# Wider value matmuls in the first block's attention, with a padded view of V and its semaphore

A Trainium2 kernel in raw Bass, reviewed for correctness before it was run.

## The reference

~~~python
import math
import jax, jax.numpy as jnp
from jax import lax
import numpy as np
D_MODEL = 1024
BATCH = 1
SEQ = 1024
DEPTH = 1
ATTN_HEADS = 8
ATTN_KV_GROUPS = 2
HEAD_DIM = 64
IDX_HEADS = 4
IDX_DIM = 64
TOPK_MAX = 256
Q_BLOCK = 128
NUM_BUCKETS = 32
MAX_DISTANCE = 128
HGRN_HEADS = 4
HGRN_DIM = 128
HGRN_CHUNK = 64
CONV_W = 512
CONV_K = 3
D_FF = 4 * D_MODEL
ATTN_W = ATTN_HEADS * HEAD_DIM
KV_W = ATTN_KV_GROUPS * HEAD_DIM
HGRN_W = HGRN_HEADS * HGRN_DIM
N_BRANCH = 3
EPS = 1e-6
SPLITS = (ATTN_W, KV_W, KV_W,
          IDX_HEADS * IDX_DIM, IDX_DIM, IDX_HEADS,
          HGRN_W, HGRN_W, HGRN_W, HGRN_W,
          CONV_W, CONV_W, CONV_W,
          N_BRANCH * D_MODEL)
D_IN_PROJ = sum(SPLITS)
def _rmsnorm(x, g):
    xf = x.astype(jnp.float32)
    y = xf * lax.rsqrt(jnp.mean(xf * xf, axis=-1, keepdims=True) + EPS)
    return (y * g.astype(jnp.float32)).astype(x.dtype)
def _split_cols(p):
    offs, acc = [], 0
    for w in SPLITS[:-1]:
        acc += w
        offs.append(acc)
    return jnp.split(p, offs, axis=-1)
def _t5_bucket(dist):
    max_exact = NUM_BUCKETS // 2
    d = jnp.maximum(dist, 0)
    df = jnp.maximum(d, 1).astype(jnp.float32)
    large = max_exact + (jnp.log(df / max_exact) / math.log(MAX_DISTANCE / max_exact)
                         * (NUM_BUCKETS - max_exact)).astype(jnp.int32)
    large = jnp.minimum(large, NUM_BUCKETS - 1)
    return jnp.where(d < max_exact, d, large)
def _dsa_attention(q, k, v, qi, ki, wi, rel_bias):
    b, s = q.shape[0], q.shape[1]
    n_sel = min(TOPK_MAX, s // 4)
    nb = s // Q_BLOCK
    npg = ATTN_HEADS // ATTN_KV_GROUPS
    scale = HEAD_DIM ** -0.5
    wi = wi * (IDX_HEADS ** -0.5 * IDX_DIM ** -0.5)
    key_pos = jnp.arange(s)
    bidx = jnp.arange(b)[:, None, None]
    def blocks(a):
        return jnp.moveaxis(a.reshape((b, nb, Q_BLOCK) + a.shape[2:]), 1, 0)
    def one_block(args):
        blk, q_b, qi_b, wi_b = args
        t = blk * Q_BLOCK + jnp.arange(Q_BLOCK)
        sc = jax.nn.relu(jnp.einsum('bqhd,bsd->bqhs', qi_b, ki))
        sc = jnp.einsum('bqhs,bqh->bqs', sc, wi_b).astype(jnp.float32)
        causal = key_pos[None, :] <= t[:, None]
        sc = jnp.where(causal[None], sc, -jnp.inf)
        _, idx = lax.top_k(sc, n_sel)
        valid = idx <= t[None, :, None]
        k_sel = k[bidx, idx]
        v_sel = v[bidx, idx]
        qg = q_b.reshape(b, Q_BLOCK, ATTN_KV_GROUPS, npg, HEAD_DIM)
        logits = jnp.einsum('bqgnd,bqkgd->bqgnk', qg, k_sel).astype(jnp.float32) * scale
        bias = rel_bias[_t5_bucket(t[None, :, None] - idx)]
        bias = jnp.moveaxis(bias, -1, 2).reshape(b, Q_BLOCK, ATTN_KV_GROUPS, npg, n_sel)
        logits = jnp.where(valid[:, :, None, None, :], logits + bias.astype(jnp.float32), -jnp.inf)
        p = jax.nn.softmax(logits, axis=-1).astype(v.dtype)
        o = jnp.einsum('bqgnk,bqkgd->bqgnd', p, v_sel)
        return o.reshape(b, Q_BLOCK, ATTN_W)
    out = lax.map(one_block, (jnp.arange(nb), blocks(q), blocks(qi), blocks(wi)))
    return jnp.moveaxis(out, 0, 1).reshape(b, s, ATTN_W)
def _hgrn2(q, f_logit, i, lb):
    b, s = q.shape[0], q.shape[1]
    nc = s // HGRN_CHUNK
    f32 = jnp.float32
    z = f_logit.astype(f32)
    lb = lb.astype(f32).reshape(HGRN_HEADS, HGRN_DIM)
    log_f = jnp.logaddexp(jnp.log(lb), jnp.log1p(-lb) + jax.nn.log_sigmoid(z))
    kk = (1.0 - lb) * jax.nn.sigmoid(-z)
    def chunks(a):
        return a.reshape(b, nc, HGRN_CHUNK, HGRN_HEADS, HGRN_DIM).transpose(1, 0, 3, 2, 4)
    tri = jnp.tril(jnp.ones((HGRN_CHUNK, HGRN_CHUNK), dtype=bool))
    def step(state, inp):
        qc, kc, ic, gc = inp
        G = jnp.cumsum(gc, axis=2)
        diff = G[:, :, :, None, :] - G[:, :, None, :, :]
        decay = jnp.exp(jnp.where(tri[:, :, None], diff, -jnp.inf))
        attn = jnp.einsum('bhtd,bhsd,bhtsd->bhts', qc, kc, decay)
        o = attn @ ic + jnp.einsum('bhtd,bhdv->bhtv', qc * jnp.exp(G), state)
        g_last = G[:, :, -1:, :]
        state = (jnp.exp(g_last[:, :, 0, :, None]) * state
                 + jnp.einsum('bhsd,bhsv->bhdv', kc * jnp.exp(g_last - G), ic))
        return state, o
    s0 = jnp.zeros((b, HGRN_HEADS, HGRN_DIM, HGRN_DIM), f32)
    _, o = lax.scan(step, s0, (chunks(q.astype(f32)), chunks(kk), chunks(i.astype(f32)), chunks(log_f)))
    return o.transpose(1, 0, 3, 2, 4).reshape(b, s, HGRN_HEADS, HGRN_DIM)
def _short_conv(u, w):
    kern = w[:, None, :].astype(u.dtype)
    return lax.conv_general_dilated(u, kern, (1,), [(CONV_K - 1, 0)],
                                    dimension_numbers=('NWC', 'WIO', 'NWC'),
                                    feature_group_count=u.shape[-1])
def first_inputs(seed: int = 0) -> dict:
    key = jax.random.key(seed)
    ks = jax.random.split(key, 16)
    f32 = jnp.float32
    def nrm(k, shape, scale):
        return jax.random.normal(k, shape, f32) * scale
    def gain(k, shape):
        return 1.0 + 0.02 * jax.random.normal(k, shape, f32)
    return {
        'x': nrm(ks[0], (BATCH, SEQ, D_MODEL), 1.0),
        'rel_bias': nrm(ks[1], (NUM_BUCKETS, ATTN_HEADS), 0.5),
        'hgrn_lb': nrm(ks[2], (DEPTH, HGRN_W), 1.0),
        'ln_mix_g': gain(ks[3], (DEPTH, D_MODEL)),
        'w_in': nrm(ks[4], (DEPTH, D_MODEL, D_IN_PROJ), D_MODEL ** -0.5),
        'q_norm_g': gain(ks[5], (DEPTH, HEAD_DIM)),
        'k_norm_g': gain(ks[6], (DEPTH, HEAD_DIM)),
        'hgrn_norm_g': gain(ks[7], (DEPTH, HGRN_DIM)),
        'conv_w': nrm(ks[8], (DEPTH, CONV_K, CONV_W), CONV_K ** -0.5),
        'w_up_attn': nrm(ks[9], (DEPTH, ATTN_W, D_MODEL), ATTN_W ** -0.5),
        'w_up_hgrn': nrm(ks[10], (DEPTH, HGRN_W, D_MODEL), HGRN_W ** -0.5),
        'w_up_conv': nrm(ks[11], (DEPTH, CONV_W, D_MODEL), CONV_W ** -0.5),
        'w_out': nrm(ks[12], (DEPTH, D_MODEL, D_MODEL), D_MODEL ** -0.5),
        'ln_mlp_g': gain(ks[13], (DEPTH, D_MODEL)),
        'w_mlp_up': nrm(ks[14], (DEPTH, D_MODEL, D_FF), D_MODEL ** -0.5),
        'w_mlp_down': nrm(ks[15], (DEPTH, D_FF, D_MODEL), D_FF ** -0.5),
    }
def first_block(x, rel_bias, hgrn_lb, ln_mix_g, w_in, q_norm_g, k_norm_g, hgrn_norm_g,
              conv_w, w_up_attn, w_up_hgrn, w_up_conv, w_out, ln_mlp_g, w_mlp_up, w_mlp_down):
    b, s, _ = x.shape
    lb_all = jnp.cumsum(jax.nn.softmax(hgrn_lb.astype(jnp.float32), axis=0), axis=0)
    lb_all = lb_all - lb_all[0]
    for l in range(DEPTH):
        h = _rmsnorm(x, ln_mix_g[l])
        proj = h @ w_in[l]
        (aq, ak, av, iq, ik, iw, hq, hf, hi, hg, cb, cc, ch, gates) = _split_cols(proj)
        q = _rmsnorm(aq.reshape(b, s, ATTN_HEADS, HEAD_DIM), q_norm_g[l])
        k = _rmsnorm(ak.reshape(b, s, ATTN_KV_GROUPS, HEAD_DIM), k_norm_g[l])
        v = av.reshape(b, s, ATTN_KV_GROUPS, HEAD_DIM)
        y_attn = _dsa_attention(q, k, v, iq.reshape(b, s, IDX_HEADS, IDX_DIM), ik, iw, rel_bias)
        o = _hgrn2(hq.reshape(b, s, HGRN_HEADS, HGRN_DIM), hf.reshape(b, s, HGRN_HEADS, HGRN_DIM),
                   hi.reshape(b, s, HGRN_HEADS, HGRN_DIM), lb_all[l])
        y_hgrn = (_rmsnorm(o, hgrn_norm_g[l]).astype(x.dtype)
                  * jax.nn.silu(hg.reshape(b, s, HGRN_HEADS, HGRN_DIM))).reshape(b, s, HGRN_W)
        y_conv = cb * _short_conv(cc * ch, conv_w[l])
        g = jax.nn.sigmoid(gates.reshape(b, s, N_BRANCH, D_MODEL))
        mixed = (g[:, :, 0] * (y_attn @ w_up_attn[l])
                 + g[:, :, 1] * (y_hgrn @ w_up_hgrn[l])
                 + g[:, :, 2] * (y_conv @ w_up_conv[l]))
        x = x + mixed @ w_out[l]
        h = _rmsnorm(x, ln_mlp_g[l])
        x = x + jnp.square(jax.nn.relu(h @ w_mlp_up[l])) @ w_mlp_down[l]
    return x
MLA_HEADS = 4
QK_NOPE_DIM = 128
QK_ROPE_DIM = 64
QK_DIM = QK_NOPE_DIM + QK_ROPE_DIM
V_HEAD_DIM = 128
Q_LORA_RANK = 512
KV_LORA_RANK = 256
MLA_WIDTH = MLA_HEADS * V_HEAD_DIM
ROPE_THETA = 10000.0
POOL_WINDOWS = (2, 4, 8, 16)
POOL_GROUPS = len(POOL_WINDOWS)
POOL_WIDTH = D_MODEL - MLA_WIDTH
POOL_GROUP_DIM = POOL_WIDTH // POOL_GROUPS
MIX_WIDTH = MLA_WIDTH + POOL_WIDTH
IN_SPLITS = (Q_LORA_RANK, KV_LORA_RANK, QK_ROPE_DIM, MLA_WIDTH, POOL_WIDTH, POOL_WIDTH)
IN_WIDTH = sum(IN_SPLITS)
RMS_EPS = 1e-6
LN_EPS = 1e-5
def rms_norm(x, g):
    xf = x.astype(jnp.float32)
    inv = lax.rsqrt(jnp.mean(xf * xf, axis=-1, keepdims=True) + RMS_EPS)
    return (xf * inv).astype(x.dtype) * g
def layer_norm(x, g, b):
    xf = x.astype(jnp.float32)
    mu = jnp.mean(xf, axis=-1, keepdims=True)
    var = jnp.mean(jnp.square(xf - mu), axis=-1, keepdims=True)
    return ((xf - mu) * lax.rsqrt(var + LN_EPS)).astype(x.dtype) * g + b
def rope_cos_sin(positions, dtype):
    half = QK_ROPE_DIM // 2
    inv_freq = ROPE_THETA ** (-jnp.arange(half, dtype=jnp.float32) / half)
    ang = positions.astype(jnp.float32)[..., None] * inv_freq
    return jnp.cos(ang).astype(dtype), jnp.sin(ang).astype(dtype)
def apply_rope(t, cos, sin):
    t1, t2 = jnp.split(t, 2, axis=-1)
    return jnp.concatenate([t1 * cos - t2 * sin, t1 * sin + t2 * cos], axis=-1)
def mla_branch(x_q, x_kv, k_rope_raw, positions, q_norm_g, w_uq, kv_norm_g, w_ukv):
    B, S, _ = x_q.shape
    cos, sin = rope_cos_sin(positions, x_q.dtype)
    q = (rms_norm(x_q, q_norm_g) @ w_uq).reshape(B, S, MLA_HEADS, QK_DIM)
    q_nope, q_rope = q[..., :QK_NOPE_DIM], q[..., QK_NOPE_DIM:]
    q_rope = apply_rope(q_rope, cos[:, :, None, :], sin[:, :, None, :])
    kv = (rms_norm(x_kv, kv_norm_g) @ w_ukv).reshape(B, S, MLA_HEADS, QK_NOPE_DIM + V_HEAD_DIM)
    k_nope, v = kv[..., :QK_NOPE_DIM], kv[..., QK_NOPE_DIM:]
    k_rope = apply_rope(k_rope_raw, cos, sin)
    scale = QK_DIM ** -0.5
    nb = S // Q_BLOCK
    qn_b = q_nope.reshape(B, nb, Q_BLOCK, MLA_HEADS, QK_NOPE_DIM).transpose(1, 0, 2, 3, 4)
    qr_b = q_rope.reshape(B, nb, Q_BLOCK, MLA_HEADS, QK_ROPE_DIM).transpose(1, 0, 2, 3, 4)
    pos_b = positions.reshape(B, nb, Q_BLOCK).transpose(1, 0, 2)
    neg = jnp.finfo(jnp.float32).min
    def attend(args):
        qn, qr, pq = args
        s = (jnp.einsum('bqhd,bkhd->bhqk', qn, k_nope)
             + jnp.einsum('bqhr,bkr->bhqk', qr, k_rope)).astype(jnp.float32) * scale
        mask = pq[:, None, :, None] >= positions[:, None, None, :]
        p = jax.nn.softmax(jnp.where(mask, s, neg), axis=-1)
        return jnp.einsum('bhqk,bkhd->bqhd', p.astype(v.dtype), v)
    o = lax.map(attend, (qn_b, qr_b, pos_b))
    return o.transpose(1, 0, 2, 3, 4).reshape(B, S, MLA_WIDTH)
def pool_branch(u, pool_w, pool_scale):
    B, S, _ = u.shape
    uf = u.astype(jnp.float32).reshape(B, S, POOL_GROUPS, POOL_GROUP_DIM)
    cs = jnp.concatenate([jnp.zeros((B, 1, POOL_GROUPS, POOL_GROUP_DIM), jnp.float32),
                          jnp.cumsum(uf, axis=1)], axis=1)
    hi = jnp.arange(S) + 1
    means = []
    for g, w in enumerate(POOL_WINDOWS):
        lo = jnp.maximum(hi - w, 0)
        cnt = (hi - lo).astype(jnp.float32)[None, :, None]
        means.append((cs[:, hi, g] - cs[:, lo, g]) / cnt)
    pooled = jnp.stack(means, axis=2) - uf
    mixed = jnp.einsum('bsgc,gcd->bsgd', pooled.astype(u.dtype), pool_w)
    return mixed.reshape(B, S, POOL_WIDTH) * pool_scale
def second_inputs(seed: int = 0) -> dict:
    key = jax.random.key(seed)
    ks = jax.random.split(key, 12)
    beta = (8.0 * DEPTH) ** -0.25
    nrm = jax.random.normal
    return {
        "x": nrm(ks[0], (BATCH, SEQ, D_MODEL), jnp.float32),
        "positions": jnp.broadcast_to(jnp.arange(SEQ, dtype=jnp.int32), (BATCH, SEQ)),
        "w_in": nrm(ks[1], (D_MODEL, IN_WIDTH), jnp.float32) * D_MODEL ** -0.5,
        "q_norm_g": 1.0 + 0.05 * nrm(ks[2], (Q_LORA_RANK,), jnp.float32),
        "w_uq": nrm(ks[3], (Q_LORA_RANK, MLA_HEADS * QK_DIM), jnp.float32) * Q_LORA_RANK ** -0.5,
        "kv_norm_g": 1.0 + 0.05 * nrm(ks[4], (KV_LORA_RANK,), jnp.float32),
        "w_ukv": nrm(ks[5], (KV_LORA_RANK, MLA_HEADS * (QK_NOPE_DIM + V_HEAD_DIM)), jnp.float32) * KV_LORA_RANK ** -0.5,
        "pool_w": nrm(ks[6], (POOL_GROUPS, POOL_GROUP_DIM, POOL_GROUP_DIM), jnp.float32) * POOL_GROUP_DIM ** -0.5,
        "pool_scale": 1.0 + 0.1 * nrm(ks[7], (POOL_WIDTH,), jnp.float32),
        "w_out": nrm(ks[8], (MIX_WIDTH, D_MODEL), jnp.float32) * (MIX_WIDTH ** -0.5) * beta,
        "ln_g": 1.0 + 0.05 * nrm(ks[9], (DEPTH, D_MODEL), jnp.float32),
        "ln_b": 0.02 * nrm(ks[10], (DEPTH, D_MODEL), jnp.float32),
    }
def second_block(x, positions, w_in, q_norm_g, w_uq, kv_norm_g, w_ukv, pool_w, pool_scale, w_out, ln_g, ln_b):
    alpha = (2.0 * DEPTH) ** 0.25
    splits = [int(c) for c in np.cumsum(IN_SPLITS)[:-1]]
    for layer in range(DEPTH):
        h = x @ w_in
        x_q, x_kv, k_rope_raw, gate_a, u_pool, gate_b = jnp.split(h, splits, axis=-1)
        y_a = mla_branch(x_q, x_kv, k_rope_raw, positions, q_norm_g, w_uq, kv_norm_g, w_ukv) * jax.nn.silu(gate_a)
        y_b = pool_branch(u_pool, pool_w, pool_scale) * jax.nn.silu(gate_b)
        mix = jnp.concatenate([y_a, y_b], axis=-1) @ w_out
        x = layer_norm(alpha * x + mix, ln_g[layer], ln_b[layer])
    return x
def setup_inputs(seed=0):
    out = dict(first_inputs(seed))
    for name, value in second_inputs(seed + 1).items():
        if name != "x":
            out[name + "_2"] = value
    return out
def reference(
    x, rel_bias, hgrn_lb, ln_mix_g, w_in, q_norm_g, k_norm_g, hgrn_norm_g, conv_w, w_up_attn,
    w_up_hgrn, w_up_conv, w_out, ln_mlp_g, w_mlp_up, w_mlp_down, positions_2, w_in_2,
    q_norm_g_2, w_uq_2, kv_norm_g_2, w_ukv_2, pool_w_2, pool_scale_2, w_out_2, ln_g_2, ln_b_2,
):
    x = first_block(
        x, rel_bias, hgrn_lb, ln_mix_g, w_in, q_norm_g, k_norm_g, hgrn_norm_g, conv_w,
        w_up_attn, w_up_hgrn, w_up_conv, w_out, ln_mlp_g, w_mlp_up, w_mlp_down,
    )
    return second_block(
        x, positions_2, w_in_2, q_norm_g_2, w_uq_2, kv_norm_g_2, w_ukv_2, pool_w_2,
        pool_scale_2, w_out_2, ln_g_2, ln_b_2,
    )
_drawn_inputs = setup_inputs
def setup_inputs(seed=0):
    import zlib
    import numpy as np
    out = dict(_drawn_inputs(seed))
    spreads = {}
    factors = {'q_norm_g': 8.0,
     'k_norm_g': 8.0,
     'hgrn_norm_g': 8.0,
     'ln_mlp_g': 3.107,
     'q_norm_g_2': 8.0,
     'kv_norm_g_2': 8.0,
     'ln_b_2': 2.87}
    for name, (base, spread) in spreads.items():
        noise = np.random.default_rng([zlib.crc32(name.encode()), seed]).standard_normal(out[name].shape)
        drawn = base * np.exp(spread * noise) if base else spread * noise
        out[name] = __import__('jax').numpy.asarray(drawn.astype(out[name].dtype))
    for name, factor in factors.items():
        out[name] = (out[name] * factor).astype(out[name].dtype)
    return out
~~~

## The kernel before

This version passed the check below.

Parts that the change does not touch are left out, as marked.

~~~python
from contextlib import ExitStack
import numpy as np
import concourse.bass as bass
from concourse import mybir
F32 = mybir.dt.float32
F32R = mybir.dt.float32r
I32 = mybir.dt.int32
BF16 = mybir.dt.bfloat16
ACT = mybir.ActivationFunctionType
ALU = mybir.AluOpType
AX = mybir.AxisListType
P = 128
S = 1024
D = 1024
NT = D // P
NB = S // P
HALF = 512
EPS = 1e-6
LN_EPS = 1e-5
HEADS, HD, TOPK = 8, 64, 256
IDX_HEADS = 4
BUCKETS, MAX_DIST = 32, 128
HG_HEADS = 4
LEVELS = 7
CONV_T = 4
D_FF = 4096
MLA_HEADS = 4
POOL_WINDOWS = (2, 4, 8, 16)
ROPE_HALF = 32
NEG = -1.0e30
FILL = -1.0e38
PICKED = -3.0e38
TWO_PI = 2.0 * np.pi
MAGIC = 1.5 * 2.0 ** 23
N_QK, N_CONV, N_HG, N_GATE = 9, 12, 16, 24
N_IN = N_QK + N_CONV + N_HG + N_GATE
N_UP = 24
N_OUT = 8
N_GROUP = 4
N_MLP = 16 * N_GROUP
N_IN2 = 19
N_UQ = 6
N_UKV = 8
N_OUT2 = 16
FIRST = {}
# ... lines 46 to 50 left out
N_UNITS = _n
CST = {}
# ... lines 53 to 58 left out
N_CST = _c
# ... lines 60 to 91 left out
    swap = np.zeros((P, P), np.float32)
    for o in range(P):
        swap[o ^ ROPE_HALF, o] = 1.0 if o & ROPE_HALF else -1.0
    put("swap", swap)
    masks = np.zeros((P, LEVELS + 1, P), np.int32)
    for lv in range(LEVELS):
        m = 64 >> lv
        same = (i[:, None] // (2 * m)) == (i[None, :] // (2 * m))
        masks[:, lv, :] = same & ((i[:, None] // m) % 2 == 0) & ((i[None, :] // m) % 2 == 1)
    masks[:, LEVELS, :] = np.eye(P, dtype=np.int32)
    return c, masks.reshape(P, -1)
SMALL = {}
_c = 0
for _name, _w in (("ln_mix", 8), ("ln_mlp", 8), ("hg_norm", 1), ("q_norm", 1), ("k_norm", 1), ("conv", 12),
                  ("pool_scale", 4), ("q_norm_2", 4), ("kv_norm_2", 2), ("ln_g", 8), ("ln_b", 8)):
    SMALL[_name] = (_c, _w)
    _c += _w
N_SMALL = _c
N_ATT = NB * HEADS
def ahead(i):
    return i + 3 if i + 3 < N_ATT // 2 else max(N_ATT // 2 - 1, min(i + 1, N_ATT - 1))
def attention_uses(st, heads):
    uses, n = [("qk", st, 0)], NB * heads
    for i in range(n + 3):
        uses += [("qk", st, i + 1)] * (i + 1 < n)
        uses += [("yT", st, (i - 2) // heads - 1)] * (i >= 3 and (i - 2) % heads == 0)
    return uses
def gate_phase():
    order = [("G",)] * 4 + [("iT", 0)]
    for h in range(HG_HEADS):
        order += [("lv", h, 0), ("lv", h, 1)] + [("stat", "hg", h - 1)] * (h > 0) + [("G",)]
        order += [("lv", h, 2), ("lv", h, 3), ("G",), ("lv", h, 4), ("lv", h, 5), ("G",)]
        order += [("lv", h, 6), ("lv", h, 7), ("Ga",), ("kT", h), ("Gb",), ("dS", h), ("Ga",), ("o", h)]
        order += [("iT", h + 1)] * (h + 1 < HG_HEADS) + [("Gb",)]
    order += [("stat", "hg", HG_HEADS - 1)]
    assert sum(key[0] in ("G", "Gb") for key in order) == N_GATE
    return order
GATE_PHASE = gate_phase()
def misc_plan():
    uses = [("stat", "x"), "iwT"]
    uses += [("idx", b, h) for b in range(2, NB) for h in range(IDX_HEADS)]
    uses += ["vT", "bias"]
    uses += [("stat", "qk", j) for j in range(5)]
    uses += [key for key in GATE_PHASE if key[0] not in ("G", "Ga", "Gb")]
    uses += ["ss1"]
    uses += [("pool", g) for g in range(4)]
    uses += [("stat", "xq"), ("stat", "xkv"), ("swap", 0), ("swap", 1), ("swap", 2)]
    uses += [("v2T", h) for h in range(MLA_HEADS)]
    uses += attention_uses(1, MLA_HEADS)
    uses += [("shift", 0), ("shift", 1), ("mu", 0), ("m2", 0), ("mu", 1), ("m2", 1)]
    plan, ready, free = {}, [0, 0], [0, 0]
    for m, key in enumerate(uses):
        s = m % 2
        ready[s] += not (isinstance(key, tuple) and key[0] == "stat")
        plan[key] = (s, ready[s], free[s])
        free[s] += 1
    return plan
STATS = [("x", NT)] + [(("qk", j), 1) for j in range(5)] + [(("hg", h), 1) for h in range(HG_HEADS)]
STATS += [("xq", 4), ("xkv", 2)]
STAT_BASE, STAT_NO = {}, {}
_c = 0
for _i, (_k, _w) in enumerate(STATS):
    STAT_BASE[_k], STAT_NO[_k] = _c, _i
    _c += _w
def build(nc, t):
    with ExitStack() as ctx:
        BASE = 16512
        MISC = misc_plan()
        def sem(name):
            return ctx.enter_context(nc.semaphore(name))
        def at(name, kb, shape, dt=F32):
            return nc.alloc_sbuf_tensor_at(name, shape, dt, offset=BASE + int(kb * 1024))
        raw = at("raw", 0, [P, 2, 1024])
        w_hi = at("w_hi", 8, [P, 2, 1024], F32R)
        w_lo = at("w_lo", 16, [P, 2, 1024], F32R)
        actA = at("actA", 24, [P, 2, NT, S], F32R)
        X0 = at("X0", 88, [P, NT, S])
        att = at("att", 88, [P, N_QK, S])
        pen = at("pen", 124, [P, 4608])
        V1 = at("V1", 144, [P, NB, P])
        penB = at("penB", 149, [P, 4608], BF16)
        qkh = at("qkh", 100, [P, 5, S], F32R)
        qr4 = at("qr4", 203.5, [P, S])
        ik_up = at("ik_up", 154, [P, S])
        stage = at("stage", 158, [P, 4, S])
        sq = at("sq", 176, [P, 2, S])
        cst = at("cst", 184, [P, N_CST])
        small = at("small", 194.5, [P, N_SMALL])
        iw = at("iw", 195, [P, NB, IDX_HEADS])
        tiny = at("tiny", 195.125, [P, 32])
        top8 = at("top8", 195.25, [P, 8])
        rb = at("rb", 195.3125, [BUCKETS, HEADS])
        hmask = at("hmask", 195.5, [P, LEVELS + 1, P], I32)
        rstd = at("rstd", 199.5, [P, S])
        assert 184 * 1024 + N_CST * 4 <= 194.5 * 1024 and N_SMALL * 4 <= 512
        hq = at("hq", 88, [P, 4, S])
        hG = at("hG", 104, [P, S])
        hk = at("hk", 108, [P, S])
        hE = at("hE", 112, [P, 2, S])
        hW = at("hW", 120, [P, 2, S])
        hattn = at("hattn", 128, [P, NB, P])
        hiT = at("hiT", 132, [P, NB, P])
        hkT = at("hkT", 136, [P, NB, P])
        hS = at("hS", 140, [P, NB, P])
        hqG = at("hqG", 144, [P, S])
        hy = at("hy", 203.5, [P, S])
        cin = at("cin", 88, [P, 3 * CONV_T, S])
        cu = sq[:, 0, :]
        cy = at("cy", 136, [P, 3, S])
        qk_rstd = [att[:, j, :] for j in range(3)] + [att[:, 8, :], qr4[:, :]]
        kD = at("kD", 104, [P, 2, S], F32R)
        kL = at("kL", 112, [P, 2, S], F32R)
        qS = at("qS", 88, [P, 2, HEADS, P], F32R)
        toep = at("toep", 120, [P, HEADS, 256])
        pslot = at("pslot", 128, [P, 3, S])
        Pr = [at(f"Pr{i}", kb, [P, S]) for i, kb in enumerate((176, 180, 96, 100))]
        PT = [at("PT0", 195.5, [P, S]), at("PT1", 140, [P, S])]
        O1 = [at("O1_0", 174, [P, HALF]), at("O1_1", 199.5, [P, HALF])]
        yin = [at("yin0", 203.5, [P, HALF]), at("yin1", 205.5, [P, HALF])]
        low4 = tiny[:, 0:4]
        sums = tiny[:, 8:24]
        recips = tiny[:, 24:32]
        yT = at("yT", 158, [P, 4, S])
        ysp = at("ysp", 24, [P, 12, 2, S], F32R)
        gates = at("gates", 120, [P, 2, 3, S])
        prod = at("prod", 144, [P, 2, S])
        mixed = at("mixed", 152, [P, NT, S])
        xB = at("xB", 88, [P, NT, S])
        tmpn = at("tmpn", 158, [P, 2, S])
        actB = at("actB", 120, [P, 2, NT, S], F32R)
        mt = [at("mt0", 195.5, [P, S]), at("mt1", 203.5, [P, S])]
        sq2 = at("sq2", 80, [P, 2, S])
        u2 = at("u2", 24, [P, 4, S])
        gb = at("gb", 40, [P, 4, S])
        xq = at("xq", 56, [P, 4, S])
        xkv = at("xkv", 72, [P, 2, S])
        poolw = at("poolw", 195.5, [P, 4, P])
        kr = at("kr", 195.5, [P, S])
        posb = at("posb", 203.5, [P, S])
        posi = at("posi", 203.5, [P, S], I32)
        xqS = at("xqS", 120, [P, 2, 4, S], F32R)
        xkvS = at("xkvS", 152, [P, 2, 2, S], F32R)
        tmp2 = at("tmp2", 168, [P, 2, S])
        v4 = at("v4", 56, [P, 4, S])
        V2 = at("V2", 168, [P, NB, HALF])
        qr = at("qr", 80, [P, 2, S])
        qr_lo = at("qr_lo", 80, [P, 2, S], F32R)
        qr_hi = at("qr_hi", 176, [P, 2, S], F32R)
        kr_hi = at("kr_hi", 199.5, [P, S], F32R)
        kr_lo = at("kr_lo", 195.5, [P, S], F32R)
        q2st = at("q2st", 56, [P, 2, 2, S], F32R)
        k2 = at("k2", 120, [P, 2, 4, S], F32R)
        q2S = at("q2S", 72, [P, 2, 3, 4, P], F32R)
        cs = at("cs", 72, [P, 2, S])
        pen2 = [at("pen2_0", 84, [P, S]), at("pen2_1", 68, [P, S])]
        ang = at("ang", 56, [P, 2, S])
        cs0 = at("cs0", 64, [P, 2, S])
        at2 = dict(L=at("b_L", 152, [P, 2, S]), Pm=at("b_P", 160, [P, 2, S]), PT=at("b_PT", 56, [P, 2, S]),
                   O=[at("b_O0", 64, [P, HALF]), at("b_O1", 66, [P, HALF])])
        rtmp = at("rtmp", 168, [P, S])
        mu = at("mu", 24, [P, S])
# ... lines 253 to 260 left out
        pair = [ctx.enter_context(nc.psum_tensor(f"pair{i}", [P, 2 * HALF], F32)) for i in range(4)]
        proj = nc.dram_tensor("proj", (N_CONV + N_HG + N_GATE, P, S), F32, kind="Internal").ap()
        ydram = nc.dram_tensor("ydram", (8, P, S), F32, kind="Internal").ap()
        q_hi_d = nc.dram_tensor("q_hi_d", (64, HEADS, S), F32, kind="Internal").ap()
        q_lo_d = nc.dram_tensor("q_lo_d", (64, HEADS, S), F32, kind="Internal").ap()
        k_hi_d = nc.dram_tensor("k_hi_d", (64, 2, S), F32, kind="Internal").ap()
        k_lo_d = nc.dram_tensor("k_lo_d", (64, 2, S), F32, kind="Internal").ap()
        v_d = nc.dram_tensor("v_d", (P, NB, P), F32, kind="Internal").ap()
        rows_d = nc.dram_tensor("rows_d", (HEADS, 384), F32, kind="Internal")
        skew = nc.dram_tensor("skew", (HEADS, P, 384), F32, kind="Internal")
        cs_d = nc.dram_tensor("cs_d", (P, 2, S), F32, kind="Internal").ap()
        q2_d = nc.dram_tensor("q2_d", (P, 2, 4, S), F32, kind="Internal").ap()
        qr_d = nc.dram_tensor("qr_d", (P, 4, S), F32, kind="Internal").ap()
# ... lines 274 to 302 left out
        toep_in = sem("toep_in")
        v_in = sem("v_in")
        qk_hi = sem("qk_hi")
        qk_lo = sem("qk_lo")
# ... lines 307 to 392 left out
        EPSV = C("rope")[:, 1:2]
        LNEPSV = C("rope")[:, 2:3]
# ... lines 395 to 398 left out
        def s_out(i):
            if i >= N_ATT // 2:
                return pair[2 + i % 2]
            return pair[2 + (i % 4) // 2][:, (i % 2) * HALF:(i % 2 + 1) * HALF]
        def o_out(b):
            return pair[1][:, (b % 2) * HALF:(b % 2 + 1) * HALF]
        def yT_out(b):
            return o_out(b) if b + 1 < NB else pair[2][:, 0:HALF]
        def wide(i):
            return max(0, i - N_ATT // 2)
# ... lines 409 to 441 left out
        def _(sp):
# ... lines 443 to 479 left out
            wait_ready(sp, ("o", last))
            sp.dma_start(V1[:, :, :], v_d).then_inc(v_in, 16)
            for par in range(2):
                sp.wait_ge(conv_out[2 * par], 16)
# ... lines 484 to 585 left out
        def _(pe):
# ... lines 587 to 712 left out
                        out = mpair(key)[:, c * P:(c + 1) * P]
                        mm = nc.tensor.matmul(out, hiT[:, c, :], hattn[:, c, :], start=True, stop=(c == 0))
                        if c:
                            mm = nc.tensor.matmul(out, hS[:, c, :], hqG[:, c * P:(c + 1) * P],
                                                  start=False, stop=True)
                    mm.then_inc(R(key), 1)
            def attention(st, heads, dv, buf, logits, values, i0, b0):
                N = NB * heads
                def qk(i):
                    key = ("qk", st, i)
                    wait_room(pe, key)
                    logits(i // heads, i % heads, mpair(key)).then_inc(R(key), 1)
                def turn(i):
                    pe.wait_ge(p_ok, i0 + i + 1)
                    if i0 + i > 0:
                        pe.wait_ge(pT_ok, i0 + i)
                    for kb in range(n_keys(st, i // heads) // P):
                        mm = nc.tensor.transpose(pair[0][:, kb * P:(kb + 1) * P],
                                                 buf["Pm"][:, i % 2, kb * P:(kb + 1) * P], C("ident"))
                    mm.then_inc(pT_ps, 1)
                def pv(i):
                    b, h = i // heads, i % heads
                    pe.wait_ge(pT_ok, i0 + i + 1)
                    if i0 + i >= 2:
                        pe.wait_ge(o_ok, i0 + i - 1)
                    nk = n_keys(st, b) // P
                    for kb in range(nk):
                        a = (i % 2) * HALF
                        mm = nc.tensor.matmul(pair[1][:, a:a + dv], buf["PT"][:, i % 2, kb * P:(kb + 1) * P],
                                              values(kb, h), start=(kb == 0), stop=(kb == nk - 1))
                    mm.then_inc(pv_ok, 1)
                def turn_out(b):
                    pe.wait_ge(o_ok, i0 + (b + 1) * heads)
                    transposes(("yT", st, b), lambda c: buf["O"][b % 2][:, c * P:(c + 1) * P], 4)
                qk(0)
                for i in range(N + 3):
                    if i + 1 < N:
                        qk(i + 1)
                    if i < N:
                        turn(i)
                    if 1 <= i <= N:
                        pv(i - 1)
                    if 3 <= i and (i - 2) % heads == 0:
                        turn_out((i - 2) // heads - 1)
            def logits1(i):
                b, h = i // HEADS, i % HEADS
                n, out, q = P * (b + 1), s_out(i), qS[:, b % 2, h, :]
                if h == 0:
                    pe.wait_ge(q_block[b % 2], 32 * (b // 2 + 1))
                if i >= 4:
                    pe.wait_ge(l1_ok, i - 3 if i < N_ATT // 2 else i - 1)
                chunks = [slice(c0, min(c0 + HALF, n)) for c0 in range(0, n, HALF)]
                for c in chunks:
                    nc.tensor.matmul(out[:, c], q, kD[:, h // 4, c], start=True, stop=False)
                for c in chunks:
                    mm = nc.tensor.matmul(out[:, c], q[0:64, :], kL[0:64, h // 4, c], start=False, stop=True)
                mm.then_inc(s_ps, 1)
            def turn1(i):
                nk = i // HEADS + 1
                pe.wait_ge(p1_ok, i + 1)
                if i:
                    pe.wait_ge(t0_ok, i)
                for kb in range(min(nk, 4)):
                    mm = nc.tensor.transpose(pair[0][:, kb * P:(kb + 1) * P], Pr[i % 4][:, kb * P:(kb + 1) * P],
                                             C("ident"))
                mm.then_inc(t0_ps, 1)
                if nk > 4:
                    if wide(i):
                        pe.wait_ge(t1_ok, wide(i))
                    for kb in range(4, nk):
                        mm = nc.tensor.transpose(pair[0][:, kb * P:(kb + 1) * P],
                                                 Pr[i % 4][:, kb * P:(kb + 1) * P], C("ident"))
                    mm.then_inc(t1_ps, 1)
            def values1(i):
                b, h = i // HEADS, i % HEADS
                g = (h // 4) * 64
                pe.wait_ge(t0_ok, i + 1)
                if h == 0 and b >= 2:
                    pe.wait_ge(yT_ok, b - 1)
                if i == 0:
                    pe.wait_ge(v_in, 16)
                for kb in range(b + 1):
                    if kb == 4:
                        pe.wait_ge(t1_ok, wide(i) + 1)
                    mm = nc.tensor.matmul(o_out(b)[:, h * 64:(h + 1) * 64], PT[i % 2][:, kb * P:(kb + 1) * P],
                                          V1[:, kb, g:g + 64], start=(kb == 0), stop=(kb == b))
                mm.then_inc(pv1_ok, 1)
            def turn_out1(b):
                pe.wait_ge(o1_ok, b + 1)
                for c in range(4):
                    mm = nc.tensor.transpose(yT_out(b)[:, c * P:(c + 1) * P], O1[b % 2][:, c * P:(c + 1) * P],
                                             C("ident"))
                mm.then_inc(yT_ps, 1)
            pe.wait_ge(k_in, 48)
            pe.wait_ge(unit_out[0], (N_IN + 1) // 2)
            pe.wait_ge(unit_out[1], N_IN // 2)
            wait_done(pe, ("o", HG_HEADS - 1))
            wait_done(pe, ("stat", "hg", HG_HEADS - 1))
            issued = 0
            for i in range(N_ATT + 1):
                while i < N_ATT and issued <= ahead(i):
                    logits1(issued)
                    issued += 1
                if i < N_ATT:
                    turn1(i)
                if i >= 1:
                    values1(i - 1)
                if i % HEADS == 2 and i > HEADS:
                    turn_out1(i // HEADS - 1)
            turn_out1(NB - 1)
            base = NT + 4
            yh = lambda br: lambda k: ysp[:, 4 * br + k, 0, :]
            yl = lambda br: lambda k: ysp[:, 4 * br + k, 1, :]
            for u in range(3):
                ok, first = (branch_lo, 8 * u) if u < 2 else (lo_ok, NT)
                product_first(FIRST["up"] + u, 4, yh(u), yl(u), ok, first, 2 if u < 2 else 1)
            for u in range(3, 6):
                n = FIRST["up"] + u
                product(n, n % 2, n // 2, 4, yh(u % 3), yl(u % 3))
            with pe.Fori(1, N_UP // 6) as i:
                for u in range(6):
                    n = FIRST["up"] + u
                    product(i * 6 + n, n % 2, i * 3 + n // 2, 4, yh(u % 3), yl(u % 3))
            product_first(FIRST["out"], 8, hA, lA, lo_ok, base)
            products(FIRST["out"] + 1, N_OUT - 1, 8, hA, lA)
            hB = lambda k: actB[:, 0, k, :]
            lB = lambda k: actB[:, 1, k, :]
            for g in range(N_GROUP):
                n0 = FIRST["mlp"] + 16 * g
                if g == 0:
                    product_first(n0, 8, hB, lB, lo_ok, base + NT)
                    pe.wait_ge(ss_sum, NT + 1)
                    wait_room(pe, "ss1")
                    for half in range(2):
                        cols = slice(half * HALF, (half + 1) * HALF)
                        mm = nc.tensor.matmul(mpair("ss1")[:, cols], C("mean1024"), mt[1][:, cols],
                                              start=True, stop=True)
                    mm.then_inc(R("ss1"), 1)
                    products(n0 + 1, 7, 8, hB, lB)
                else:
                    products(n0, 8, 8, hB, lB)
                product_first(n0 + 8, 8, hA, lA, u_ok, 8 * g)
                products(n0 + 9, 7, 8, hA, lA)
            base += 3 * NT
            product_first(FIRST["in2"], 8, hB, lB, lo_ok, base - NT)
            products(FIRST["in2"] + 1, 13, 8, hB, lB)
            pe.wait_ge(poolw_in, 16)
            for g in range(4):
                key = ("pool", g)
                pe.wait_ge(pooled_ok, g + 1)
                wait_room(pe, key)
                for half in range(2):
                    cols = slice(half * HALF, (half + 1) * HALF)
                    mm = nc.tensor.matmul(mpair(key)[:, cols], poolw[:, g, :], u2[:, g, cols],
                                          start=True, stop=True)
                mm.then_inc(R(key), 1)
            n = FIRST["in2"] + 14
            product(n, n % 2, n // 2, 8, hB, lB)
            stat("xq", "mean512", 4)
            products(FIRST["in2"] + 15, 4, 8, hB, lB)
            qh, ql = (lambda k: xqS[:, 0, k, :]), (lambda k: xqS[:, 1, k, :])
            product_first(FIRST["uq"], 4, qh, ql, lo_ok, base)
            stat("xkv", "mean256", 2)
            def swap(r):
                key = ("swap", r)
                src = qr[:, r, :] if r < 2 else kr[:, :]
# ... lines 879 to 914 left out
            for h in range(2, 4):
                wait_done(pe, ("v2T", h))
            attention(1, MLA_HEADS, P, at2, logits2, lambda kb, h: V2[:, kb, h * P:(h + 1) * P],
                      0, 0)
            def half_product(j, half):
# ... lines 920 to 954 left out
        def _(act):
# ... lines 956 to 1011 left out
            wait_ready(act, "vT")
            nc.scalar.copy(V1[:, :, :].rearrange("p a b -> p (a b)"), mpair("vT")[:, :]).then_inc(F("vT"), 1)
            act.wait_ge(unit_out[0], 5)
            wait_done(act, "vT")
            act.dma_start(v_d, V1[:, :, :]).then_inc(v_parked, 16)
            act.wait_ge(idx_used, 6 * IDX_HEADS)
            wait_ready(act, "bias")
            nc.scalar.mul(sq[0:HEADS, 0, 0:384], mpair("bias")[0:HEADS, 0:384], float(HD) ** 0.5) \
              .then_inc(F("bias"), 1)
            wait_done(act, "bias")
# ... lines 1022 to 1175 left out
            def attention(st, heads, buf, i0):
                N = NB * heads
                for i in range(N + 1):
# ... lines 1179 to 1186 left out
                    if i >= 1:
                        w = n_keys(st, (i - 1) // heads)
                        act.wait_ge(pT_ps, i0 + i)
                        if i >= 3:
                            act.wait_ge(pv_ok, i0 + i - 2)
                        nc.scalar.copy(buf["PT"][:, (i - 1) % 2, 0:w], pair[0][:, 0:w]).then_inc(pT_ok, 1)
            def softmax1(i):
                b, h = i // HEADS, i % HEADS
# ... lines 1195 to 1201 left out
            for i in range(N_ATT):
# ... lines 1203 to 1206 left out
                if i >= 2:
                    act.wait_ge(pv1_ok, i - 1)
                nc.scalar.copy(PT[i % 2][:, 0:w], pair[0][:, 0:w]).then_inc(t0_ok, 1)
            act.wait_ge(yT_ok, NB)
            def load_gates(j):
# ... lines 1212 to 1366 left out
        def _(dve):
# ... lines 1368 to 1372 left out
            V = nc.vector
# ... lines 1374 to 1392 left out
            V.tensor_scalar(iw[:, :, :], mpair("iwT")[:, :].rearrange("p (a b) -> p a b", b=P)[:, :, 64:68],
                            float(IDX_HEADS) ** -0.5 * float(HD) ** -0.5, None, ALU.mult).then_inc(F("iwT"), 1)
            wait_done(dve, "iwT")
            c = 0
# ... lines 1397 to 1539 left out
                dS = mpair(("dS", h))
                step(V.tensor_copy(hS[:, 1, :], dS[:, 0:P]))
                for c in range(1, NB - 1):
                    ins = V.scalar_tensor_tensor(hS[:, c + 1, :], hS[:, c, :], tiny[:, c:c + 1],
                                                 dS[:, c * P:(c + 1) * P], ALU.mult, ALU.add)
                    if c < NB - 2:
                        step(ins)
                    else:
                        ins.then_inc(F(("dS", h)), 1)
            gate_o(HG_HEADS - 1)
            finish(HG_HEADS - 1)
            def attention(st, heads, dv, scale, buf, i0, b0, mask, write):
                N = NB * heads
                for i in range(N + 4):
                    if i < N:
                        b, h = i // heads, i % heads
                        w, key = n_keys(st, b), ("qk", st, i)
                        m = mask(b, h)
                        wait_ready(dve, key)
                        if i >= 2:
                            dve.wait_ge(p_ok, i0 + i - 1)
                        V.tensor_tensor_reduce(buf["L"][:, i % 2, 0:w], mpair(key)[:, 0:w], m, scale, -3.0e38,
                                               ALU.add, ALU.max, tiny[:, 8 + i % 4:9 + i % 4]) \
                         .then_inc(F(key), 1)
                        wait_done(dve, key)
                        V.tensor_scalar(tiny[:, 12 + i % 4:13 + i % 4], tiny[:, 8 + i % 4:9 + i % 4], -1.0,
                                        None, ALU.mult).then_inc(nm_ok, 1)
                    if 2 <= i < N + 2:
                        j = i - 2
                        b, h = j // heads, j % heads
                        dve.wait_ge(p_ok, i0 + j + 1)
                        step(V.reciprocal(tiny[:, 20 + j % 4:21 + j % 4], tiny[:, 16 + j % 4:17 + j % 4]))
                        dve.wait_ge(pv_ok, i0 + j + 1)
                        if h == 0 and b >= 2:
                            wait_ready(dve, ("yT", st, b - 2))
                        a = (j % 2) * HALF
                        V.tensor_scalar(buf["O"][b % 2][:, h * dv:(h + 1) * dv], pair[1][:, a:a + dv],
                                        tiny[:, 20 + j % 4:21 + j % 4], None, ALU.mult).then_inc(o_ok, 1)
                    if i >= 4 and (i - 3) % heads == 0:
                        b = (i - 3) // heads - 1
                        key = ("yT", st, b)
                        wait_ready(dve, key)
                        src = mpair(key)[:, 0:HALF].rearrange("p (a b) -> p a b", b=P)
                        write(b, src).then_inc(F(key), 1)
            for s in range(4):
                dve.wait_ge(spilled[s], 16 * (N_CONV + N_HG + N_GATE) // 4)
            def mask1(i):
                n = P * (i // HEADS + 1)
                dve.wait_ge(s_ps, i + 1)
                dve.wait_ge(near_ok, i + 1)
                if i >= 4:
                    dve.wait_ge(t0_ps, i - 3)
                    if wide(i - 3):
                        dve.wait_ge(t1_ps, wide(i - 3))
                V.tensor_tensor_reduce(Pr[i % 4][:, 0:n], s_out(i)[:, 0:n], pslot[:, i % 3, 0:n],
                                       -float(HD) ** -0.5, 3.0e38, ALU.add, ALU.min,
                                       low4[:, i % 4:i % 4 + 1]).then_inc(l1_ok, 1)
            def second_half(i):
                n = P * (i // HEADS + 1)
                dve.wait_ge(t1_ps, wide(i) + 1)
                dve.wait_ge(pv1_ok, i - 1)
                V.tensor_copy(PT[i % 2][:, HALF:n], pair[0][:, HALF:n]).then_inc(t1_ok, 1)
            def normalise(b):
                s = (b % 2) * HEADS
                dve.wait_ge(p1_ok, HEADS * (b + 1))
                if b:
                    dve.wait_ge(o1_ok, b)
                V.reciprocal(recips[:, :], sums[:, s:s + HEADS]).then_inc(recip_ok, 1)
                dve.wait_ge(recip_ok, b + 1)
                dve.wait_ge(pv1_ok, HEADS * (b + 1))
                if b >= 2:
                    dve.wait_ge(yT_ps, b - 1)
                view = lambda a: a.rearrange("p (h d) -> p h d", d=HD)
                V.tensor_tensor(view(O1[b % 2][:, :]), view(o_out(b)),
                                recips[:, :].rearrange("p (h o) -> p h o", o=1).broadcast_to([P, HEADS, HD]),
                                ALU.mult).then_inc(o1_ok, 1)
            def store_out(b):
                dve.wait_ge(yT_ps, b + 1)
                V.tensor_copy(yT[:, :, b * P:(b + 1) * P], yT_out(b).rearrange("p (a b) -> p a b", b=P)) \
                 .then_inc(yT_ok, 1)
            dve.wait_ge(squares_used, STAT_BASE[("hg", HG_HEADS - 1)] + 1)
            masked = 0
            for i in range(N_ATT + 1):
                while i < N_ATT and masked <= ahead(i):
                    mask1(masked)
                    masked += 1
                if i >= N_ATT // 2 and i < N_ATT:
                    second_half(i)
                if i % HEADS == 1 and i > HEADS:
                    normalise(i // HEADS - 1)
                if i % HEADS == 3 and i > HEADS:
                    store_out(i // HEADS - 1)
            normalise(NB - 1)
            store_out(NB - 1)
            dve.wait_ge(yT_ok, NB)
            for k in range(4):
                low(NT + k, ysp[:, 8 + k, 1, :], yT[:, k, :], ysp[:, 8 + k, 0, :])
            first = FIRST["up"]
            with dve.Fori(0, 4) as i:
                for jj in range(2):
                    mx = mixed[:, bass.ds(i * 2 + jj, 1), :].rearrange("p a n -> p (a n)")
                    for br in range(3):
                        n = first + 3 * jj + br
                        par, hn = n % 2, i * 3 + n // 2
                        dve.wait_ge(unit_mm, i * 6 + (n + 1))
                        if br == 0:
                            dve.wait_ge(gate_ok, i * 2 + (jj + 1))
                        dst = mx if br == 0 else prod[:, br - 1, :]
                        V.tensor_tensor(dst, pair[par][:, :], gates[:, jj, br, :], ALU.mult) \
                         .then_inc(unit_out[par], 1)
                        dve.wait_ge(unit_out[par], hn + 1)
                        if br == 1:
                            V.tensor_tensor(mx, mx, prod[:, 0, :], ALU.add).then_inc(mix_step, 1)
                        if br == 2:
                            dve.wait_ge(mix_step, i * 2 + (jj + 1))
                            V.tensor_tensor(mx, mx, prod[:, 1, :], ALU.add).then_inc(mixed_ok, 1)
            base = NT + 4
            dve.wait_ge(mixed_ok, NT)
            for j in range(NT):
                low(base + j, actA[:, 1, j, :], mixed[:, j, :], actA[:, 0, j, :])
            dve.wait_ge(x_in, 16 * NT)
            def add_x(n, par, hn, rel):
                dve.wait_ge(unit_mm, n + 1)
                x = tile(xB, rel)
                V.tensor_tensor(x, pair[par][:, :], x, ALU.add).then_inc(unit_out[par], 1)
            V.memset(mt[1][:, :], 0.0).then_inc(ss_sum, 1)
            base += NT
            for j in range(NT):
                n = FIRST["out"] + j
                add_x(n, n % 2, n // 2, j)
                dve.wait_ge(unit_out[n % 2], n // 2 + 1)
                x = xB[:, j, :]
                dve.wait_ge(ss_sum, j + 1)
                V.tensor_tensor(mt[0][:, :], x, x, ALU.mult).then_inc(ss_sq, 1)
                dve.wait_ge(hi_ok, base + j + 1)
                V.scalar_tensor_tensor(actB[:, 1, j, :], x, SM("ln_mlp", j), actB[:, 0, j, :].bitcast(F32),
                                       ALU.mult, ALU.subtract).then_inc(lo_ok, 1)
                dve.wait_ge(ss_sq, j + 1)
                V.tensor_tensor(mt[1][:, :], mt[1][:, :], mt[0][:, :], ALU.add).then_inc(ss_sum, 1)
            base += NT
            dve.wait_ge(lo_ok, base)
            dve.wait_ge(rstd_ok, 11)
            for g in range(N_GROUP):
                n0 = FIRST["mlp"] + 16 * g
                if g:
                    dve.wait_ge(unit_mm, n0)
                def split_u(n, par, hn, rel):
                    c = n - (FIRST["mlp"] + 8 * g)
                    dve.wait_ge(unit_mm, n + 1)
                    if not isinstance(n, int) or c >= 2:
                        dve.wait_ge(u_ok, c - 1)
                    V.scalar_tensor_tensor(mt[par][:, :], pair[par][:, :], 0.0, rstd[:, :],
                                           ALU.max, ALU.mult).then_inc(unit_out[par], 1)
                    dve.wait_ge(relu_ok, c + 1)
                    V.tensor_copy(tile(actA, rel, 0), mt[par][:, :]).then_inc(hfin, 1)
                    dve.wait_ge(hfin, c + (HG_HEADS + 1))
                    V.tensor_tensor(tile(actA, rel, 1), mt[par][:, :], tile(actA, rel, 0).bitcast(F32),
                                    ALU.subtract).then_inc(u_ok, 1)
                if g == 0:
                    for n in range(n0, n0 + 8):
                        split_u(n, n % 2, n // 2, n - n0)
# ... lines 1701 to 1726 left out
            LIM = 3.1415925
# ... lines 1728 to 1915 left out
BY_POOL = (6, 7)
# ... lines 1917 to 1930 left out
def kernel(**inputs):
# ... lines 1932 to 1963 left out
    small = [by_tile(a["ln_mix_g"][0]), by_tile(a["ln_mlp_g"][0]), by_tile(a["hgrn_norm_g"][0]),
             np.tile(a["q_norm_g"][0], 2)[:, None], np.tile(a["k_norm_g"][0], 2)[:, None],
# ... lines 1966 to 1977 left out
    t = {k: nc.dram_tensor(k, v.shape, mybir.dt.from_np(v.dtype), kind="ExternalInput").ap()
         for k, v in arrays.items()}
    t["outT"] = nc.dram_tensor("outT", (D, S), F32, kind="ExternalOutput").ap()
# ... lines 1981 to 1984 left out
~~~

## The change

Each attention value product in the first block now streams 128 columns of V instead of 64. The upper 64 columns land in the next head's slice of the output bank, and that head's own product then overwrites them. The last head keeps 64 columns so that the output stays inside its bank. A padded view `V1w`, with 64 zeroed columns after V, keeps the widest read in written memory, and the matmul waits for both the V load and the zero fill.

~~~diff
--- before.py
+++ after.py
@@ -168,8 +168,9 @@
         X0 = at("X0", 88, [P, NT, S])
         att = at("att", 88, [P, N_QK, S])
         pen = at("pen", 124, [P, 4608])
         V1 = at("V1", 144, [P, NB, P])
+        V1w = at("V1w", 144, [P, NB * P + HD])
         penB = at("penB", 149, [P, 4608], BF16)
         qkh = at("qkh", 100, [P, 5, S], F32R)
         qr4 = at("qr4", 203.5, [P, S])
         ik_up = at("ik_up", 154, [P, S])
@@ -789,14 +790,15 @@
                 pe.wait_ge(t0_ok, i + 1)
                 if h == 0 and b >= 2:
                     pe.wait_ge(yT_ok, b - 1)
                 if i == 0:
-                    pe.wait_ge(v_in, 16)
+                    pe.wait_ge(v_in, 17)
                 for kb in range(b + 1):
                     if kb == 4:
                         pe.wait_ge(t1_ok, wide(i) + 1)
-                    mm = nc.tensor.matmul(o_out(b)[:, h * 64:(h + 1) * 64], PT[i % 2][:, kb * P:(kb + 1) * P],
-                                          V1[:, kb, g:g + 64], start=(kb == 0), stop=(kb == b))
+                    cols = HD if h == HEADS - 1 else 2 * HD
+                    mm = nc.tensor.matmul(o_out(b)[:, h * HD:h * HD + cols], PT[i % 2][:, kb * P:(kb + 1) * P],
+                                          V1w[:, kb * P + g:kb * P + g + cols], start=(kb == 0), stop=(kb == b))
                 mm.then_inc(pv1_ok, 1)
             def turn_out1(b):
                 pe.wait_ge(o1_ok, b + 1)
                 for c in range(4):
@@ -1616,8 +1618,9 @@
             def store_out(b):
                 dve.wait_ge(yT_ps, b + 1)
                 V.tensor_copy(yT[:, :, b * P:(b + 1) * P], yT_out(b).rearrange("p (a b) -> p a b", b=P)) \
                  .then_inc(yT_ok, 1)
+            V.memset(V1w[:, NB * P:], 0.0).then_inc(v_in, 1)
             dve.wait_ge(squares_used, STAT_BASE[("hg", HG_HEADS - 1)] + 1)
             masked = 0
             for i in range(N_ATT + 1):
                 while i < N_ATT and masked <= ahead(i):
~~~

## The check

The check is the build for the chip, then a run in the instruction-level simulator with its race detector on. The run must end, and the outputs must be finite and agree with the reference within bounds. The ways it can end:

A. it passes
B. a data race: two accesses to the same memory (SBUF, PSUM or DRAM) that nothing orders, a PSUM bank conflict among them
C. a semaphore race: a wait that different increments can meet, or an increment or clear that is not ordered with a wait and can change what the wait sees
D. deadlock or hang: instructions wait on each other for ever, whether the build finds the cycle, the simulator stops, or the run times out
E. NaN or inf turns up in an output or on the way
F. wrong values: finite, but they differ from the reference by more than the check allows
G. a read of memory that was never written or still holds another tile's data, or an access out of bounds
H. the build refuses the kernel: no space, an operand or instruction that the hardware rules do not allow, or a check of the builder such as low-precision accumulation
I. the chip stops the program with an error

## The review, before the run

**Output columns and bank.** Heads run in order on PE. Head h writes `o_out(b)[:, h * HD:h * HD + cols]`.
- For h = 0..6 this covers 64h to 64h+128. Head 6 ends at 384+128 = 512, the end of the bank. Head 7 uses `cols = HD` and covers 448..512. No write reaches the other half of `pair[1]`.
- The surplus in head h+1's slice is replaced by that head's `start=(kb == 0)` matmul. Head h's finished slice lies below that write and keeps its data.
- The Trainium skill's page "PSUM — Partial Sum Buffer" says a starting matmul clears the written bits of the whole bank but not the data. The old kernel already relied on this between heads.
- Each group closes with `stop=(kb == b)` before the next one opens, so no two groups are open in a bank. All these writes come from PE in program order.

**PSUM readers.** `normalise(b)` waits `pv1_ok` at `HEADS * (b + 1)`, which is after head 7. By then every surplus column has been overwritten. `turn_out1` writes the same bank only after `o1_ok`. Block b+2 waits `yT_ok` at b + 1. The bank set per block is unchanged, so no new conflict arises between engines.

**V1w bounds.** The widest read is kb = 7, g = 64, cols = 128, which is columns 960..1088. The tensor has `NB * P + HD` = 1088 columns. For smaller kb with g = 64, the read runs into the first half of the next V block. That block is already loaded, because the single DMA fills all of `V1` before i = 0 proceeds. The tail is read only at b = 7, heads 4..6, and it holds zeros.

**SBUF aliasing.** `V1w` covers 144 to 148.25 KB.
- The first 4 KB is exactly `V1`, with the same strides.
- The tail at 148..148.25 misses `hqG` (144..148), `cy` (136..148), `PT[1]` (140..144), `gates` (120..144) and `penB` (from 149).
- `prod[:, 1, :]` (148..152) does cover it. DVE writes that only after `unit_mm` waits on products that PE issues after the attention loop. This is the same ordering that already protected `V1` from `prod[:, 0, :]`.
- `xqS`, `actB` and `k2` belong to later phases.
- Some allocations near `mu` are not shown. `mu` itself belongs to the final layer norm.
- Reading bytes through `V1w` that were written through `V1` depends on tracking by address, as the kernel's fixed overlapping allocations suggest.

**Semaphore `v_in`.** This deserves the least trust. The DMA adds 16, and the DVE `V.memset(V1w[:, NB * P:], 0.0).then_inc(v_in, 1)` adds 1, with no order between them.
- The only visible wait is `pe.wait_ge(v_in, 17)`, and the total is 16 + 1 = 17. Neither part alone can satisfy it: 15 partial engine completions plus 1 give only 16, and the DMA alone gives 16. Both writes are therefore ordered before the first value matmul, and PE order covers the rest.
- The skill's page "DMA: Bandwidth & Descriptors" advises a dedicated DMA semaphore that starts at zero and is waited on at multiples of 16. This code breaks that habit, since the memset may fire first and leave 1. The count is still exact. A strict detector or builder check could object. A hidden second wait on `v_in` at 16 would be a real race, but none is visible.

**Deadlock.** The memset follows the `spilled` waits in the DVE program and has no wait of its own. It comes before the first `mask1`, whose result PE needs anyway. No cycle is added.

**Numerics and initialisation.** Columns of a matmul are independent, so the kept columns get the same operands and the same accumulation order. All dtypes stay F32, and the surplus values are finite.

**Shapes.** lhsT is 128×128 and rhs is 128×128 or 128×64, within the 512-column limit.

Chances: A 78%, B 4%, C 8%, D 1%, E 2%, F 2%, G 2%, H 2%, I 1%.
Forecast: A.

## The result

The version read memory that it had not written, or went out of bounds.

~~~text
RuntimeError: Attempt to read data for sbuf tensor V1w_57 (id: 14) accessed memory that's potentially conflicting with
  - V1_56 (line 163, 
~~~

## The repair

A later version passed the same check. Against the failing version:

~~~diff
--- before.py
+++ after.py
@@ -162,20 +162,20 @@
         def at(name, kb, shape, dt=F32):
             return nc.alloc_sbuf_tensor_at(name, shape, dt, offset=BASE + int(kb * 1024))
         raw = at("raw", 0, [P, 2, 1024])
         w_hi = at("w_hi", 8, [P, 2, 1024], F32R)
         w_lo = at("w_lo", 16, [P, 2, 1024], F32R)
         actA = at("actA", 24, [P, 2, NT, S], F32R)
         X0 = at("X0", 88, [P, NT, S])
         att = at("att", 88, [P, N_QK, S])
         pen = at("pen", 124, [P, 4608])
-        V1 = at("V1", 144, [P, NB, P])
         V1w = at("V1w", 144, [P, NB * P + HD])
+        V1 = V1w[:, 0:NB * P].rearrange("p (a b) -> p a b", b=P)
         penB = at("penB", 149, [P, 4608], BF16)
         qkh = at("qkh", 100, [P, 5, S], F32R)
         qr4 = at("qr4", 203.5, [P, S])
         ik_up = at("ik_up", 154, [P, S])
         stage = at("stage", 158, [P, 4, S])
         sq = at("sq", 176, [P, 2, S])
         cst = at("cst", 184, [P, N_CST])
         small = at("small", 194.5, [P, N_SMALL])
         iw = at("iw", 195, [P, NB, IDX_HEADS])
~~~

## Why

The change gives the same bytes two names. `V1 = at("V1", 144, [P, NB, P])` and `V1w = at("V1w", 144, [P, NB * P + HD])` are two separate calls of `nc.alloc_sbuf_tensor_at` at the same offset. The first NB * P = 1024 columns of `V1w` are exactly the bytes of `V1`. Only the last 64 columns belong to `V1w` alone.

The writers and the reader then use different names:
- SP loads the values with `sp.dma_start(V1[:, :, :], v_d).then_inc(v_in, 16)`.
- DVE writes only the tail, with `V.memset(V1w[:, NB * P:], 0.0).then_inc(v_in, 1)`, which is columns 1024..1088.
- PE reads `V1w[:, kb * P + g:kb * P + g + cols]`.

In the code shown, nothing writes columns 0..1023 through `V1w`.

PE first reaches `values1(0)`, where b = 0, h = 0 and g = 0. Its only trip is kb = 0, and `cols` is 128, so it reads columns 0..128. Those bytes were last filled through `V1`, so to the simulator they are `V1`'s data. The message says this: reading `V1w_57` "accessed memory that's potentially conflicting with" `V1_56`. The matmul operand is the only read of `V1w` in the change, so it must be the refused access. By PE program order the refusal should fall on this first product. The message as printed names no instruction.

The text "line 163" does not single anything out. The repair's hunk begins at line 162 with `def at`, so 163 is the shared `return nc.alloc_sbuf_tensor_at(...)`, which every tensor made by `at` passes through.

Bounds are not the fault. The widest read ends at 7 * 128 + 64 + 128 = 1088, the declared width. Timing is not the fault either: the wait for 17 needs both the full 16 of the load and the 1 of the fill.

The repair removes one of the two allocations. `V1 = V1w[:, 0:NB * P].rearrange("p (a b) -> p a b", b=P)` makes `V1` a view of `V1w`. The copy out of `mpair("vT")`, the store to `v_d`, the reload from `v_d`, the memset and the matmul now all touch one tensor. Deleting `at("V1", ...)` and adding the view is the whole repair. The `V1w` line stays as it was, and the rest of the hunk is context.

The repair moves no byte, adds no wait and changes no matmul. The data was already ordered; what was wrong was the declaration of which tensor the bytes belong to. The repair makes that declaration true, and the check stays active on these bytes. It is therefore a proper cure for the simulator's complaint, with no change to the data flow.

The printed repair leaves the wait at 17, the memset and the wider columns untouched, and that version passed. This clears them as causes.

Some points stay open. The message is cut off after the first conflicting tensor, so others may have followed. The evidence does not tell whether the simulator keeps ownership per byte or per tensor, nor whether it would have mattered which of the load and the memset came last.

## On a chip

Probably no harm on a chip from the two names, since it was the simulator's tensor check that objected. The skill's page "SBUF — State Buffer" describes an operand as a start address with step and count pairs, so the chip sees no tensor name; the code gives both names the same addresses, and `pe.wait_ge(v_in, 17)` orders both writes before the read. In the failing and the repaired version alike, the memset shares `v_in` with the DMA, against the rule for DMA semaphores that the review cites; nothing here tests that on a chip. No run on a chip is shown.

## The review in hindsight

The review came to the right place and let it go: "Reading bytes through `V1w` that were written through `V1` depends on tracking by address, as the kernel's fixed overlapping allocations suggest." It assumed that overlapping allocations may be read under either name.

Overlaps such as `X0`, `hq`, `cin` and `xB`, all at 88, point to something else: space used again by another phase. Where the code shown plainly shares live bytes, it takes a view of one tensor: `cu = sq[:, 0, :]`, `low4 = tiny[:, 0:4]`, the `qk_rstd` list over `att` and `qr4`, and `actB[:, 0, j, :].bitcast(F32)`. Against that habit, two `at(...)` calls for one live buffer stood out.

Under bounds it noted that the next block was "already loaded" by the DMA that fills `V1`, but did not ask there whether that counts for a read of `V1w`. Listing the writers of `V1w` would have given the memset alone, covering 64 of 1088 columns. G got 2%, while the least trust went to `v_in`, whose count of 17 was correct.

The analysis of columns, bank, bounds and semaphore count was sound, and the passing repair left all of those lines unchanged.

## What to carry to other kernels

When a change adds a second fixed allocation over bytes that are still live, list the writers and readers of each name separately. If a name is read where only the other name was written, the simulator can refuse the read even though addresses and waits are right. To give a live buffer a wider or reshaped form, allocate the widest tensor once and derive the other form from it by slicing and rearranging.
